# A change to a kernel

A Trainium2 kernel in raw Bass. Each change is traced through the code before it is run; then its result is given, and at the end why.

## The inputs

From the reference program:

~~~python
D_MODEL = 1024
BATCH = 1
SEQ = 256
DEPTH = 2
GRID_W = 64
CTX_LEN = 256
EPS = 1e-6
N_HEADS = 8
HEAD_DIM = 64
V_DIM = 2 * HEAD_DIM
QK_W = N_HEADS * 2 * HEAD_DIM
ATTN_W = N_HEADS * V_DIM
ROPE_HALF = HEAD_DIM // 2
ROPE_BASE = 10000.0
Q_BLOCK = 128
POOL_SIZES = (2, 4, 8, 16)
N_POOL_GROUPS = 4
POOL_W = D_MODEL
POOL_G = POOL_W // N_POOL_GROUPS
CONV_W = D_MODEL
CONV_K = 3
N_BRANCH = 3
N_MOD = 6
N_KEYS = 128
N_EXPERTS = N_KEYS * N_KEYS
PEER_HEADS = 8
PEER_TOPK = 16
PEER_QDIM = 256
PEER_HALF = PEER_QDIM // 2
PEER_CHUNK = 128
Q_OFF = 0
K_OFF = Q_OFF + QK_W
V_OFF = K_OFF + QK_W
POOL_OFF = V_OFF + ATTN_W
CIN_OFF = POOL_OFF + POOL_W
CB_OFF = CIN_OFF + CONV_W
CC_OFF = CB_OFF + CONV_W
GATE_OFF = CC_OFF + CONV_W
IN_W = GATE_OFF + N_BRANCH * D_MODEL
PLE_DIM = 256
MIX_WIDTH = D_MODEL
RET_HEAD_DIM = 128
RET_HEADS = (MIX_WIDTH // 2) // RET_HEAD_DIM
RET_WIDTH = RET_HEADS * RET_HEAD_DIM
MOBA_HEAD_DIM = 128
MOBA_WIDTH = MOBA_HEADS * MOBA_HEAD_DIM
def setup_inputs(seed=0):
    out = dict(first_inputs(seed))
    for name, value in second_inputs(seed + 1).items():
        if name != "x":
            out[name + "_2"] = value
    return out
def setup_inputs(seed=0):
    import zlib
    import numpy as np
    out = dict(_drawn_inputs(seed))
    spreads = {}
    factors = {'q_norm_g': 5.734,
     'k_norm_g': 5.631,
     'lam_vecs': 2.861,
     'attn_norm_g': 4.069,
     'pool_scale': 3.441,
     'norm_g_2': 2.954,
     'ret_norm_g_2': 6.261,
     'q_norm_g_2': 8.0,
     'k_norm_g_2': 8.0,
     'ple_norm_g_2': 15.82}
    for name, (base, spread) in spreads.items():
        noise = np.random.default_rng([zlib.crc32(name.encode()), seed]).standard_normal(out[name].shape)
        drawn = base * np.exp(spread * noise) if base else spread * noise
        out[name] = __import__('jax').numpy.asarray(drawn.astype(out[name].dtype))
    for name, factor in factors.items():
        out[name] = (out[name] * factor).astype(out[name].dtype)
    return out
~~~

## The kernel

This version passes the check below. Parts that the changes do not touch are left out, as marked.

~~~python
import math
from contextlib import ExitStack
import numpy as np
import concourse.bass as bass
from concourse import mybir
F32 = mybir.dt.float32
U32 = mybir.dt.uint32
ALU = mybir.AluOpType
ACT = mybir.ActivationFunctionType
AX_X = mybir.AxisListType.X
P = 128
BANK = 512
D = 1024
KC = D // P
SEQ = 256
# ... lines 16 to 21 left out
N_EXPERTS, N_KEYS = 16384, 128
PEER_HEADS, TOPK = 8, 16
STEPS = 2 * PEER_HEADS
# ... lines 25 to 29 left out
N_BUCKETS, MAX_DISTANCE = 32, 2048
# ... lines 31 to 39 left out
class Signal:
    def __init__(self, sem, counts, step):
        self.sem, self.counts, self.step, self.n = sem, counts, step, 0
    def inc(self, ins, *key):
        self.n += self.step
        ins.then_inc(self.sem, self.step)
        if key:
            self.counts.put(key, self.n)
        return self.n
class Lane:
    def __init__(self, name, e, ops, passed=None):
        self.name, self.e, self.ops = name, e, ops
        self.passed = {} if passed is None else passed
# ... lines 53 to 55 left out
    def inc(self, ins, *key):
        self.last = self.ops.inc(ins, *key)
    def until(self, signal, value):
        if self.passed.get(signal, 0) < value:
            self.e.wait_ge(signal.sem, value)
            self.passed[signal] = value
    def wait_ge(self, of, *key):
        signal = of.ops if isinstance(of, Lane) else of
        self.until(signal, signal.counts.at(key))
# ... lines 65 to 69 left out
    def mark(self, *key):
        self.ops.counts.put(key, max(self.ops.n, 1))
def alone(program):
    for _ in program:
        pass
def together(main, sides):
    def items():
        for first, last, program in sides:
# ... lines 78 to 81 left out
    for slot in main:
# ... lines 83 to 86 left out
class Kernel:
    def __init__(self, nc, ctx, counts, dram):
        self.nc, self.d, self.counts = nc, dram, counts
        def signal(name, step):
            return Signal(ctx.enter_context(nc.semaphore(name)), counts, step)
# ... lines 92 to 95 left out
        self.sp = Lane("sp", nc.sync, signal("sp_ops", 1))
        self.engines = (self.pe, self.act, self.dve, self.pool)
        self.w_in = [signal(f"weights_landed{s}", 16) for s in range(3)]
# ... lines 99 to 106 left out
        self.keys_in = signal("keys_landed", 16)
        self.ahead_in = signal("ahead_landed", 16)
        self.tables_in = signal("tables_landed", 16)
        self.p_in = signal("p_landed", 16)
        self.stored = signal("stored", 16)
        self.mods_out = [signal(f"mods_stored{g}", 16) for g in range(3)]
# ... lines 113 to 129 stand in the diff
        self.ident = sb("ident", P)
        self.rope = sb("rope", 2, 4, 32)
        self.small = sb("small", 640)
        self.tmp2 = sb("tmp2", 4, BANK)
        self.mrow = sb("mrow", BANK)
        self.smallu = sb("smallu", 96, dt=U32)
# ... lines 136 to 142 stand in the diff
    def ba(self, tile):
        return self.big[:, tile, 3 * D:4 * D]
# ... lines 145 to 149 left out
    def load_w(self, sp, s, parts, release, *key):
        if self.w_release[s]:
            sp.wait_ge(self.pe, *self.w_release[s])
        for dst, src in parts[:-1]:
            self.w_in[s].inc(sp.e.dma_start(dst, src))
        self.w_in[s].inc(sp.e.dma_start(*parts[-1]), "w", *key)
        self.w_release[s] = release
    def wk(self, s, kc=KC):
        return self.w[s][:, 0:kc * BANK].rearrange("p (k n) -> p k n", k=kc)
# ... lines 159 to 161 left out
    def linear_load(self, sp, name, c, source, kc=KC, last=0):
        self.load_w(sp, c % 2, [(self.wk(c % 2, kc), source(c))], (name, "mm", c, last), name, c)
    def linear_sp(self, sp, name, chunks, source, kc=KC, last=0):
        for c in range(chunks):
            self.linear_load(sp, name, c, source, kc, last)
    def linear_pe(self, pe, name, lhs, tiles, chunks, out, kc=KC, rows=P, flip=0, guard=None, beside=None):
        nb = len(tiles)
        for c in range(chunks):
            s = c % 2
            pe.wait_ge(self.w_in[s], "w", name, c)
# ... lines 172 to 182 left out
    def transposed_pe(self, pe, name, src, n_tiles, banks=8, ready=None):
        for tile in range(n_tiles):
            if ready:
                ready(tile)
            for half in range(2):
                i = 2 * tile + half
                if i >= banks:
                    pe.wait_ge(self.act, name, "turned", i - banks)
                for j in range(4):
                    ins = pe.e.transpose(self.ps[:, i % banks, j * P:(j + 1) * P], src(tile)[:, (4 * half + j) * P:(4 * half + j + 1) * P],
                                         self.ident[:, :])
                pe.inc(ins, name, "turn", i)
    def transposed_act(self, act, name, n_tiles, dst, banks=8):
        for i in range(2 * n_tiles):
            act.wait_ge(self.pe, name, "turn", i)
            tile, k0 = i // 2, 4 * (i % 2)
# ... lines 199 to 214 left out
    def norm_dve(self, dve, name, tiles, dst, slots, modulated):
        n = len(tiles)
        gain = None
        if slots is not None:
            gain, shift = self.bc[:, slots[0], :], self.bc[:, slots[2], :]
            dve.wait_ge(self.row_in[slots[0]], "row", name, 0)
        if modulated:
            dve.wait_ge(self.row_in[slots[1]], "row", name, 1)
            dve.wait_ge(self.row_in[slots[2]], "row", name, 2)
# ... lines 224 to 237 left out
    def expert_gain_dve(self, dve, name):
        gain = self.bc[:, 3, :]
        for i in range(3):
            dve.wait_ge(self.row_in[3 + i], "row", name, i)
        dve.inc(dve.x.scalar_tensor_tensor(out=gain, in0=self.bc[:, 4, :], scalar=1.0, in1=gain, op0=ALU.add, op1=ALU.mult))
# ... lines 243 to 257 left out
        dve.inc(dve.x.scalar_tensor_tensor(out=out, in0=self.h[:, tile, :], scalar=s, in1=self.bc[:, 3, :], op0=ALU.mult, op1=ALU.mult))
        dve.inc(dve.x.tensor_tensor(out, out, self.bc[:, 5, :], ALU.add), name, "normed", tile)
        if tile:
            dve.mark(name, "normed")
    def start_sp(self, sp):
# ... lines 263 to 266 left out
        for dst, src in [(self.rope[:, :, :, :], d["rope"]), (self.small[:, 312:316], d["mask"]),
                         (self.h[:, 0:2, :], d["x"].rearrange("b (t p) d -> p (b t) d", p=P))]:
            self.start_in.inc(sp.e.dma_start(dst, src))
        self.start_in.inc(sp.e.dma_start(self.h[:, 2:4, :], d["ctx"].rearrange("b (t p) d -> p (b t) d", p=P)), "start")
# ... lines 271 to 283 stand in the diff
        self.c_in.inc(sp.e.dma_start(self.small[:, 32:48].rearrange("p (k s) -> p k s", s=2), self.d["c_cols"]), "c")
        self.bmod_in.inc(sp.e.dma_start(self.ident[:, :], self.d["ident"]))
# ... lines 286 to 290 left out
    def mods_stored(self, sp, l, rows):
        for r in rows:
            for c in (2 * r, 2 * r + 1):
                sp.wait_ge(self.mods_out[(12 * l + c) % 3], "mods", 12 * l + c)
    def mod_pe(self, pe, n):
        cT, slot, bank = self.small[:, 32:48], self.mod_slot[n], 6 + n % 2
        w = self.wk(slot)
        pe.wait_ge(self.w_in[slot], "w", "mod", n)
# ... lines 299 to 310 left out
    def mod_turn_pe(self, pe, n):
        picked = self.ident[0:98, :].rearrange("p (g s) -> p g s", g=4)[:, :, 0:2]
        pe.wait_ge(self.act, "mod copied", n)
        ins = pe.e.matmul(self.ps[:, 6 + n % 2, P:P + 8], self.mrow[0:98, self.mod_place(n)], picked, start=True, stop=True)
        pe.inc(ins, "mod turned", n)
    def mod_out_act(self, act, n):
        l, c, at = n // 12, n % 12, self.mod_place(n)
        act.wait_ge(self.pe, "mod", n)
        if n >= 3:
            if (n - 3) % 12 < 4:
                act.wait_ge(self.pe, "mod turned", n - 3)
# ... lines 322 to 331 left out
    def mod_column_act(self, act, n):
        first = 32 * (n // 12) + 8 * (n % 12)
        act.wait_ge(self.pe, "mod turned", n)
# ... lines 335 to 340 left out
        dve.inc(dve.x.scalar_tensor_tensor(out=scale, in0=scale, scalar=1.0, in1=gain, op0=ALU.add, op1=ALU.mult), "mod gain", l)
# ... lines 342 to 431 left out
    def columns(self, name, l, c):
        return self.d[name][l, c].rearrange("p (k n) -> p k n", n=BANK)
# ... lines 434 to 437 left out
    def project_act(self, act, name, tiles, first, chunks, flip=0, beside=None):
# ... lines 439 to 498 left out
    def gated_sp(self, sp, l, branch, product, beside=None):
# ... lines 500 to 517 left out
    def gated_pe(self, pe, l, branch, tiles, product, beside=None):
# ... lines 519 to 553 left out
    def gated_act(self, act, l, branch, tiles, product, beside=None):
# ... lines 555 to 565 left out
    def gated_dve(self, dve, l, branch, tiles, product, first, scale_row=None, beside=None):
# ... lines 567 to 632 left out
        return dict(e=a[:, 0:1024].rearrange("p (i n) -> p i n", i=2), a=a[:, 1024:1536], aT=a[:, 1536:2048],
                    m=self.small[:, 96 + 8 * s:104 + 8 * s])
# ... lines 635 to 641 left out
        nu, total = len(units), len(units) * N_HEADS // 2
# ... lines 643 to 651 left out
        def scores(n):
            s, q = units[n % nu]
            pe.wait_ge(self.act, *key, "turned", n // nu, s, 1)
            if n >= 4:
                pe.wait_ge(self.act, *key, "o", n - 4)
            qkT = self.att_lane(s)
            for i in range(2):
                half = slice(64 * i, 64 * i + 64)
                ins = pe.e.matmul(self.ps[:, self.att_bank(n) + i, :], qkT[half, 0, q * P:(q + 1) * P], qkT[half, 1, :], start=True, stop=True)
            pe.inc(ins, *key, "scores", n)
# ... lines 662 to 691 left out
        nu, total = len(units), len(units) * N_HEADS // 2
# ... lines 693 to 732 left out
        bank = lambda n: 2 * ((n + 2) % 4)
# ... lines 734 to 744 left out
        key, total = ("att", l), len(units) * N_HEADS // 2
# ... lines 746 to 788 left out
    def residual_dve(self, dve, name, tiles, gate_rows, beside=None):
# ... lines 790 to 802 left out
    def mod_row(self, l, s, base=0):
        return lambda i: self.d["mods"][l, s:s + 1, (base + i) * D:(base + i + 1) * D]
# ... lines 805 to 873 left out
        pe.wait_ge(self.act, f"mT{l}", "turned", 2 * len(tiles) - 1)
# ... lines 875 to 1069 left out
        for turn in range(KC):
# ... lines 1071 to 1077 left out
        xT, place = self.aheadT(), self.ahead_place()
        proj_w, conv_w = self.ahead_w()
        for turn in range(KC):
# ... lines 1081 to 1102 left out
        for turn in range(KC):
# ... lines 1104 to 1126 left out
        for turn in range(KC):
# ... lines 1128 to 1139 left out
            dve.inc(dve.x.tensor_tensor(self.tmp2[:, 2, SEQ:2 * SEQ], y, place[1], ALU.mult), "ahead", "convolved", turn)
    def side_plan(self, name, stages, first, last):
        total = sum(time for _, time, _ in stages)
        plan, at, n = {"emptied": []}, first, 0
        for stage, time, by in stages:
# ... lines 1145 to 1149 left out
    def slot(self, name, stage, share, lag=0):
        at, length, _ = self.plans[name][stage]
# ... lines 1152 to 1155 left out
        use = self.plans[name][stage][2] + n
# ... lines 1157 to 1163 left out
    def side_linear_sp(self, sp, name, stage, chunks, source, slots=(0, 1)):
# ... lines 1165 to 1167 left out
    def side_linear_pe(self, pe, name, stage, chunks, lhs, slots=(0, 1), first=0, n_all=None):
# ... lines 1169 to 1198 left out
    def side_gated_pe(self, pe, name, stage, product, lhs, turned, ready=None):
# ... lines 1200 to 1248 left out
    def side_gated_dve(self, dve, name, stage, product, sg, merged, src, first, scale_row=None):
# ... lines 1250 to 1327 left out
        flat = self.big[:, :, :].rearrange("p a n -> p (a n)")
        early = flat[:, 12288:14336]
        tmp = self.tmp[:, :, :].rearrange("p a b -> p (a b)")
        w1 = self.w[1]
        turned = lambda a: a.rearrange("p (k t) -> p k t", k=KC)
        units = [w1[:, 1024 + 1024 * u:2048 + 1024 * u] for u in range(2)]
        return dict(early=turned(early), q=lambda i: early[:, i * D:(i + 1) * D], k=lambda i: self.big[:, 2 + i, 2 * D:3 * D],
                    v=lambda i: self.big[:, 2 + i, 3 * D:4 * D], xT=turned(self.tmp2[:, :, :].rearrange("p a b -> p (a b)")),
                    merged=[self.merged[:, 2 + i, :] for i in range(2)], sg=[tmp[:, i * BANK:(i + 1) * BANK] for i in range(2)],
                    gate=tmp[:, 1024:1280], y=tmp[:, 1280:1536], z=tmp[:, 1536:1536 + SEQ + 2],
                    convT=lambda k: self.big[:, 2 + k // 4, 2 * D + k % 4 * SEQ:2 * D + (k % 4 + 1) * SEQ], pooled_in=lambda i: self.big[:, 2 + i, 3 * D:4 * D],
                    band=early.rearrange("p (a w t) -> p a w t", a=2, w=4), row=self.bc[:, 5, :], taps=self.small[:, 288:312].rearrange("p (k t) -> p k t", t=3),
# ... lines 1340 to 1469 left out
        cols = lambda head: slice(head * P, (head + 1) * P)
# ... lines 1471 to 1478 left out
        def scores(u):
            head, i = u // 2, u % 2
            bank = self.side_take(pe, name, "att", 3 * head + 1 + i)
            pe.wait_ge(self.act, name, "qk turned", head)
            qkT = v["qkT"][head % 2]
            for a in range(2):
                half = slice(64 * a, 64 * a + 64)
                if a:
                    pe.wait_ge(pe, name, "half", u)
                ins = pe.e.matmul(self.ps[:, bank, a * SEQ:(a + 1) * SEQ], qkT[half, i * P:(i + 1) * P], qkT[half, SEQ:2 * SEQ], start=True, stop=True)
                pe.inc(ins, name, "scores" if a else "half", u)
# ... lines 1490 to 1516 left out
        bank = lambda u: self.side_bank(name, "att", 3 * (u // 2) + 1 + u % 2)
# ... lines 1518 to 1574 left out
        flat = self.xT[:, :, :].rearrange("p k n -> p (k n)")
# ... lines 1576 to 1602 left out
    def pairs(self, part):
        return slice(part % 4 * PART, part % 4 * PART + PART)
    def peer_sp(self, sp, l, stream, row):
        name = f"peer{l}{stream}"
        keys = self.peer_views()["keys"]
        for c in range(4):
            self.load_w(sp, c % 2, [(self.wk(c % 2), self.columns("peer_wq", l, c))], (name, "q", 4 * c + 3), name, c)
            if c == 1:
                sp.wait_ge(self.dve, f"norm2{l}{stream}", "normed")
                self.keys_in.inc(sp.e.dma_start(keys, self.d["keysT"][l]), name, "keys")
                self.load_row(sp, 0, row(5), name, "gate")
# ... lines 1614 to 1618 left out
        ready = (lambda tile: None) if stream else lambda tile: pe.wait_ge(self.dve, f"norm2{l}0", "normed", tile)
        self.transposed_pe(pe, f"{name} xT", lambda t: self.merged[:, t, :], 2, ready=ready)
        pe.wait_ge(self.act, f"{name} xT", "turned", 3)
        def query(i):
            c, g = i // 4, i % 4
            if not g:
                pe.wait_ge(self.w_in[c % 2], "w", name, c)
            if i >= 3:
                pe.wait_ge(self.act, name, "q out", i - 3)
            for k in range(KC):
                ins = pe.e.matmul(self.ps[:, 5 + i % 3, 0:256], self.wk(c % 2)[:, k, g * P:(g + 1) * P], p["xT"][:, k, :],
                                  start=k == 0, stop=k == KC - 1)
            pe.inc(ins, name, "q", i)
        def scores(step):
            tile, head = step // PEER_HEADS, step % PEER_HEADS
            pe.wait_ge(self.act, name, "q out", 2 * head + 1)
            pe.wait_ge(self.keys_in, name, "keys")
            if step:
                pe.wait_ge(self.dve, name, "ranked", step - 1)
            if step >= 2:
                pe.wait_ge(self.dve, name, "diag" if step % 2 else "eidxT", step // 2 - 1)
            for i in range(2):
                g = 2 * head + i
                ins = pe.e.matmul(p["score"][:, i * P:(i + 1) * P], p["qT"][:, tile, g, :], p["keys"][:, g * P:(g + 1) * P], start=True, stop=True)
            pe.inc(ins, name, "scores", step)
# ... lines 1644 to 1661 left out
        for at, (kind, e) in enumerate(self.peer_order()):
# ... lines 1663 to 1688 left out
    def peer_act(self, act, l, stream):
        name, p = f"peer{l}{stream}", self.peer_views()
        self.transposed_act(act, f"{name} xT", 2, p["xT"])
        for i in range(16):
            act.wait_ge(self.pe, name, "q", i)
            act.inc(act.e.copy(p["qT"][:, :, i, :], self.ps[:, 5 + i % 3, 0:256].rearrange("p (t n) -> p t n", t=2)), name, "q out", i)
            if i == 3:
                self.gate_exp_act(act, name, p, 0)
        for at, (kind, e) in enumerate(self.peer_order()):
            yield at
            if kind == "u":
                if e % TOPK == 11 and e // TOPK + 1 < STEPS:
                    self.gate_exp_act(act, name, p, e // TOPK + 1)
                if e % PART == PART - 1:
                    act.wait_ge(self.dve, name, "inner", e // PART)
                    if e >= PART:
                        act.wait_ge(self.pe, name, "weights turned", e // PART - 1)
                    act.inc(act.e.activation(p["g2"], p["g1"], ACT.Tanh), name, "tanh", e // PART)
# ... lines 1707 to 1710 left out
    def top16_dve(self, dve, s, scratch, best, idx):
        dve.inc(dve.x.max(best[:, 0:8], s))
        dve.inc(dve.x.max_index(idx[:, 0:8], best[:, 0:8], s))
        dve.inc(dve.e.match_replace(scratch, best[:, 0:8], s, -3.0e38))
        yield
        dve.inc(dve.x.max(best[:, 8:16], scratch))
        dve.inc(dve.x.max_index(idx[:, 8:16], best[:, 8:16], scratch))
    def route_dve(self, dve, l, name, p, step):
        tile, cols = step // PEER_HEADS, slice(step % PEER_HEADS * TOPK, step % PEER_HEADS * TOPK + TOPK)
# ... lines 1720 to 1781 left out
    def peer_dve(self, dve, l, stream, ahead=False):
        name, p = f"peer{l}{stream}", self.peer_views()
        dve.wait_ge(self.pe, f"{name} xT", "turn", 3)
# ... lines 1785 to 1789 left out
        routing = iter(())
        for at, (kind, e) in enumerate(self.peer_order()):
# ... lines 1792 to 1796 left out
            tile, part, step, k = e // P, e // PART, e // TOPK, e % TOPK
# ... lines 1798 to 1800 left out
            if k == 0:
                if step % 2:
                    dve.wait_ge(self.pe, name, "experts turned", part)
                    if part >= 2:
                        dve.wait_ge(self.pe, name, "sum", 16 * (part - 2) + 15)
                    dve.inc(dve.x.tensor_copy(p["eidxT"][part % 2], p["turnedE"]), name, "eidxT", part)
                alone(routing)
                routing = self.route_dve(dve, l, name, p, step + 1) if step + 1 < STEPS else iter(())
# ... lines 1809 to 1812 left out
            row = p["ring"][:, slot, :]
# ... lines 1814 to 1822 left out
    def peer_pool(self, pool, l, stream):
        name, p = f"peer{l}{stream}", self.peer_views()
        order, ring = self.peer_order(), self.ring_of(l, stream)
        for at, (kind, e) in enumerate(order):
            yield at
            tile, part, slot = e // P, e // PART, at % ring
            if at >= ring:
                before, b = order[at - ring]
                if before == "u":
                    pool.wait_ge(self.dve, name, "dot", b)
                else:
                    pool.wait_ge(self.pe, name, "sum", b // 2)
            if kind == "u":
                if e % TOPK == 0:
                    pool.wait_ge(self.dve, name, "experts", e // TOPK)
                table, index = self.d["u"], p["eidx"][tile][:, e % P:e % P + 1]
            else:
                if e % PART == 0:
                    pool.wait_ge(self.dve, name, "eidxT", part)
                i = 8 * (e % 4) + e % PART // 4
# ... lines 1843 to 1848 stand in the diff
        self.tables_in.inc(sp.e.dma_start(hot, self.d["bucket_hot"]))
        self.tables_in.inc(sp.e.dma_start(rel, self.d["rel_bias_2"]), "buckets")
# ... lines 1851 to 1853 left out
        turned = self.merged[:, 2:4, :]
        for qt in range(2):
            src = bass.AP(self.d["line"].tensor, SEQ - (qt + 1) * P, [[1, P], [BANK, 4], [1, SEQ]])
# ... lines 1857 to 1885 left out
    def second_setup_pool(self, pool):
        b4 = self.bias.rearrange("p (h q k) -> p h q k", h=4, q=2)
        for qt in range(2):
            pool.wait_ge(self.act, "bias", qt, 1)
            pool.inc(pool.e.affine_select(out=b4[:, :, qt, :], in_=b4[:, :, qt, :], compare_op=ALU.is_ge, fill=NEG_INF, base=qt * P,
                                          pattern=[[0, 4], [-1, SEQ]], channel_multiplier=1), "masked", qt)
    def in2_cols(self, c):
        part, turn, s = c // 4, (c % 4) // 2, c % 2
        first = turn * 2048 + part * 1024 + s * BANK
# ... lines 1895 to 1898 left out
    def second_sp(self, sp, i):
# ... lines 1900 to 1905 left out
        else:
            sp.wait_ge(self.dve, "qk ready", 0)
# ... lines 1908 to 2097 left out
    def heads2_act(self, act, i):
        for pair in range(RET_HEADS // 2):
# ... lines 2100 to 2114 left out
            for s in range(2):
                B = 4 * s
# ... lines 2117 to 2128 left out
    def heads2_dve(self, dve, i):
        for pair in range(RET_HEADS // 2):
            key = ("heads", i, pair)
            for s in range(2):
                B, cols = 4 * s, slice(pair * 1024 + s * 512, pair * 1024 + (s + 1) * 512)
                sT, sm = self.w[s][:, 2048:2560], self.w[s][:, 2560:3072]
                mx = self.small[:, 400 + 8 * s:408 + 8 * s]
                dve.wait_ge(self.pe, *key, "scores", s)
# ... lines 2137 to 2173 left out
    def ret_scaled_dve(self, dve, i, pair):
        dve.wait_ge(self.pool, "ret norm", i, pair, "rstd")
        for t in range(2):
            for s in range(2):
                first, n = pair * 256 + s * P, 384 + 4 * pair + 2 * t + s
# ... lines 2179 to 2186 left out
    def program_sp(self):
# ... lines 2188 to 2192 left out
        self.ahead_prep_sp(sp)
        self.peer_sp(sp, 0, 1, self.mod_row(0, 1))
# ... lines 2195 to 2201 stand in the diff
        self.stored.inc(sp.e.dma_start(self.d["out"].rearrange("b (t p) d -> p (b t) d", p=P), self.h[:, 0:2, :]), "out")
        sp.wait_ge(self.stored, "out")
    def program_pe(self):
# ... lines 2205 to 2208 left out
        self.ahead_prep_pe(pe)
        self.after(pe, "ahead ready")
# ... lines 2211 to 2217 stand in the diff
        self.second_pe(pe, 0)
        self.second_pe(pe, 1)
    def program_act(self):
# ... lines 2221 to 2229 left out
        together(self.peer_act(act, 0, 1), [(0, 512, self.ahead_act(act.beside()))])
        self.end(act, "peer01")
# ... lines 2232 to 2238 stand in the diff
        self.second_act(act, 1)
    def program_dve(self):
# ... lines 2241 to 2249 left out
        self.after(dve, "ahead ready")
        self.norm_dve(dve, "norm201", [2, 3], xn, (3, 4, 5), True)
        together(self.peer_dve(dve, 0, 1, True), [(0, 512, self.ahead_dve(dve.beside()))])
# ... lines 2253 to 2259 stand in the diff
    def program_pool(self):
# ... lines 2261 to 2267 left out
        self.norm_pool(pool, "norm201", 2)
# ... lines 2269 to 2275 stand in the diff
        self.second_pool(pool, 1)
# ... lines 2277 to 2288 left out
def tables():
# ... lines 2290 to 2294 left out
    pos = np.arange(SEQ)
# ... lines 2296 to 2315 left out
    half = N_BUCKETS // 2
# ... lines 2317 to 2323 left out
def host_arrays(inputs):
    a = {n: np.ascontiguousarray(inputs[n]) for n in DIRECT}
    for n in BY_COLUMNS:
        w = np.asarray(inputs[n])
        L, k, cols = w.shape
# ... lines 2329 to 2336 left out
    a["c_cols"] = np.ascontiguousarray(c.reshape(2, KC, P).transpose(2, 1, 0))
    a["norm1_cols"] = np.ascontiguousarray(np.asarray(a["norm1_g"]).reshape(2 * KC, P).T)
    a["conv_w"] = np.ascontiguousarray(np.asarray(inputs["conv_w"]).reshape(L, 3, KC, P).transpose(0, 3, 2, 1))
# ... lines 2340 to 2345 stand in the diff
    return a
def program(nc, arrays, known):
    dram = {n: nc.dram_tensor(f"in_{n}", a.shape, mybir.dt.from_np(a.dtype), kind="ExternalInput").ap() for n, a in arrays.items()}
    dram["mods"] = nc.dram_tensor("mods", (2, 2, 6 * D), F32).ap()
    dram["ahead"] = nc.dram_tensor("ahead", (NT, P, 4 * D), F32).ap()
    dram["ahead_conv"] = nc.dram_tensor("ahead_conv", (KC, P, SEQ), F32).ap()
    dram["line"] = nc.dram_tensor("line", (4, BANK), F32).ap()
    dram["out"] = nc.dram_tensor("out_0", (1, SEQ, D), F32, kind="ExternalOutput").ap()
# ... lines 2354 to 2367 left out
~~~

## The check

Each version is built for the chip and then run in the instruction-level simulator with its race detector on. The run must end, and the outputs must be finite and agree with the reference within bounds. A version can fail by a data race, a semaphore race, a deadlock, NaN or inf, wrong values, a read of memory that it has not written, or a refusal by the build. The simulator fills memory that was never written with NaN and refuses most reads of bytes that still belong to an earlier tile.

## Change 1, to the kernel above

~~~diff
--- before.py
+++ after.py
@@ -113,17 +113,20 @@
         self.proj_out = signal("proj_stored", 16)
         self.conv_out_sem = signal("conv_stored", 16)
         self.gathered = [signal(f"gathered{s}", 16) for s in range(RING)]
+        self.streamed = [signal(f"streamed{s}", 16) for s in range(9)]
+        self.gate_in = signal("expert_gate_landed", 16)
         self.w_release, self.mod_slot = [None, None, None], {}
         self.plans, self.beside_call = {}, {}
         self.slots = {ring: {row: at % ring for at, row in enumerate(self.peer_order())} for ring in (RING, RING_BESIDE)}
         def sb(name, *shape, dt=F32):
             return ctx.enter_context(nc.sbuf_tensor(name, [P, *shape], dt))
         self.h = sb("h", 4, D)
-        self.xT = sb("xT", KC, BANK)
+        self.arena = sb("arena", 24 * D)
+        self.xT = self.arena[:, 0:4 * D].rearrange("p (k n) -> p k n", k=KC)
+        self.bb = self.arena[:, 4 * D:8 * D]
+        self.big = self.arena[:, 8 * D:24 * D].rearrange("p (a n) -> p a n", a=4)
         self.w = [sb(f"w{s}", KC * BANK) for s in range(2)]
-        self.big = sb("big", 4, 4 * D)
         self.merged = sb("merged", 4, D)
-        self.bb = sb("bb", 16 * 256)
         self.bc = sb("bc", 6, D)
         self.w.append(self.bc[:, 0:4, :].rearrange("p a b -> p (a b)"))
         self.tmp = sb("tmp", 4, BANK)
@@ -136,7 +139,8 @@
         self.ps = ctx.enter_context(nc.psum_tensor("ps", [P, 8, BANK], F32))
         self.minus_half = self.small[:, 0:1]
         self.root_2_pi = self.small[:, 1:2]
-        self.iota = self.small[:, 48:64]
+        self.keys_iota = sb("keys_iota", N_KEYS)
+        self.iota = self.keys_iota[:, 0:TOPK]
         self.mcol = self.small[:, 320:384]
     def side_lanes(self):
         return [e.beside() for e in (self.pe, self.act, self.dve, self.pool, self.sp)]
@@ -271,13 +275,14 @@
         self.mod_load(sp, 2, 2)
         self.mod_load(sp, 3, 1)
     def start_pool(self, pool):
-        pool.inc(pool.e.iota(self.smallu[:, 64:80], pattern=[[1, TOPK]], base=0, channel_multiplier=0), "iota")
+        numbers = self.arena[:, 0:N_KEYS].bitcast(U32)
+        pool.inc(pool.e.iota(numbers, pattern=[[1, N_KEYS]], base=0, channel_multiplier=0), "iota")
     def start_dve(self, dve):
         dve.inc(dve.e.memset(self.minus_half, -0.5))
         dve.inc(dve.e.memset(self.root_2_pi, ROOT))
         dve.inc(dve.e.memset(self.ps[:, 6:8, 0:P], 0.0))
         dve.wait_ge(self.pool, "iota")
-        dve.inc(dve.e.tensor_copy(self.iota, self.smallu[:, 64:80]))
+        dve.inc(dve.e.tensor_copy(self.keys_iota[:, :], self.arena[:, 0:N_KEYS].bitcast(U32)))
     def mod_place(self, n):
         return slice((1 + n % 3) * P, (2 + n % 3) * P)
     def mods_start_sp(self, sp):
@@ -1843,6 +1848,352 @@
                 table, index = self.d["v"], p["eidxT"][part % 2][:, i:i + 1]
             ins = pool.e.indirect_dma_start(p["ring"][:, slot, :], None, table, bass.IndirectOffsetOnAxis(index, 0))
             self.gathered[slot].inc(ins, name, kind, e)
+    def dense_views(self, l, stream):
+        flat = self.arena
+        pairs = lambda first: [flat[:, first + P * t:first + P * (t + 1)] for t in range(2)]
+        low, late = self.dense_first(l, stream)
+        held = self.bc[:, 3, 0:768].rearrange("p (i t) -> p i t", i=3)
+        hot = lambda first: flat[:, first:first + BANK].rearrange("p (i k j) -> p i k j", i=2, k=TOPK)
+        slots = [self.bc[:, 0, :], self.bc[:, 1, :], self.bc[:, 2, :], flat[:, 3 * D:4 * D], flat[:, 0:D], flat[:, D:2 * D], self.bc[:, 4, :]]
+        if (l, stream) == (0, 1):
+            slots += [self.tmp[:, 2 * a:2 * a + 2, :].rearrange("p a b -> p (a b)") for a in range(2)]
+        if (l, stream) == (1, 0):
+            slots += [self.h[:, 2 + a, :] for a in range(2)]
+        return dict(picked=flat[:, 0:512].rearrange("p (t i k) -> p t i k", t=2, i=2), top=pairs(512), gates=pairs(768), cand=flat[:, 1024:1280],
+                    cand2=flat[:, 1280:1536], hot=hot(1536), hot2=hot(2048), s2=flat[:, 2560:2816], best=flat[:, 2816:2848],
+                    idxf=flat[:, 2848:2880], ab=flat[:, 2880:2912], pos2=flat[:, 2912:2944].bitcast(U32), sums=flat[:, 2944:2960],
+                    idx=self.smallu[:, 0:32], pos=self.smallu[:, 32:48], low=low, late=late, held=held, slots=slots,
+                    keys=self.bc[:, 3:5, :].rearrange("p a b -> p (a b)"), qT=self.bb.rearrange("p (t g n) -> p t g n", t=2, g=16),
+                    xT=self.merged[:, 0:2, :].rearrange("p a b -> p (a b)").rearrange("p (k t) -> p k t", k=KC),
+                    score=[self.ps[:, 2 + a, 0:256] for a in range(2)],
+                    hots=[self.bc[:, 1 + a, 0:768] for a in range(2)])
+    def dense_first(self, l, stream):
+        return (8, True) if (l, stream) == (0, 0) else (32, False)
+    def dense_unit(self, l, stream, i1):
+        low, late = self.dense_first(l, stream)
+        if i1 >= 64:
+            return 8 + i1 - 64
+        return low + i1
+    def dense_slab(self, unit, n=1):
+        return self.arena[:, 256 * unit:256 * (unit + n)]
+    def dense_items(self, l, stream):
+        low, late = self.dense_first(l, stream)
+        early = list(range(24, 64)) if late else list(range(64))
+        items, at = [], 0
+        for step in range(STEPS):
+            items.append(("scores", step, 0.3))
+            until = len(early) * (step + 1) // STEPS
+            for r in range(4):
+                items.append(("route", step, 2.0))
+                upto = at + (until - at + 3 - r) // (4 - r)
+                items += [("u", i, 0.05) for i in early[at:upto]]
+                at = upto
+        items += [("turn", 0, 0.5), ("turn", 1, 1.5)]
+        u = lambda i: ("u", i, 1.73)
+        v = lambda i: ("v", i, 1.73)
+        def groups(chunk, beside, time):
+            out, done = [], 0
+            for n in range(64):
+                out.append(("group", (chunk, n), time))
+                upto = len(beside) * (n + 1) // 64
+                out += beside[done:upto]
+                done = upto
+            return out
+        if late:
+            items += [u(i) for i in range(24)]
+            items += groups(0, [], 1.3)
+            for i in range(64):
+                items += [v(i), u(64 + i)]
+            items += groups(1, [], 1.3)
+        else:
+            items += groups(0, [u(i) for i in range(64, 88)], 0.65)
+            for i in range(40):
+                items += [v(i), u(88 + i)]
+            items += groups(1, [v(i) for i in range(40, 64)], 0.65)
+        items += [v(i) for i in range(64, 128)]
+        total = sum(time for _, _, time in items)
+        out, now = [], 0
+        for kind, n, time in items:
+            out.append((512 * now / total, kind, n))
+            now += time
+        return out
+    def dense_stream(self, l, stream):
+        items, p = self.dense_items(l, stream), self.dense_views(l, stream)
+        first = [k for at, k, n in items if k in ("turn", "u", "v")].index("turn")
+        after = [0, 6, 4, 5] + list(range(7, len(p["slots"])))
+        out, held, k = [], {}, 0
+        for at, kind, n in items:
+            if kind in ("u", "v"):
+                slot = k % 4 if k < first else after[(k - first) % len(after)]
+                out.append((kind, n, slot, held.get(slot)))
+                held[slot] = (kind, n, at)
+                k += 1
+        return out
+    def dense_slots(self, l, stream):
+        return {(kind, n): slot for kind, n, slot, _ in self.dense_stream(l, stream)}
+    def dense_sp(self, sp, l, stream):
+        name = f"peer{l}{stream}"
+        for c in range(4):
+            self.load_w(sp, c % 2, [(self.wk(c % 2), self.columns("peer_wq", l, c))], (name, "q", 4 * c + 3), name, c)
+            if c == 1:
+                sp.wait_ge(self.dve, f"norm2{l}{stream}", "normed")
+                self.keys_in.inc(sp.e.dma_start(self.dense_views(l, stream)["keys"], self.d["keysT"][l]), name, "keys")
+    def dense_pool(self, pool, l, stream):
+        name, p = f"peer{l}{stream}", self.dense_views(l, stream)
+        pool.wait_ge(self.dve, f"norm2{l}{stream}", "normed")
+        turned = False
+        for kind, n, slot, before in self.dense_stream(l, stream):
+            if before is not None:
+                yield before[2]
+                pool.wait_ge(self.pe, name, before[0], before[1])
+            elif slot in (4, 5, 6):
+                pool.wait_ge(self.pe, name, "indices turned", 1)
+            src = self.d["uT"][l * N_KEYS + n, :, :] if kind == "u" else self.d["v"][l * N_EXPERTS + n * N_KEYS:l * N_EXPERTS + (n + 1) * N_KEYS, :]
+            self.streamed[slot].inc(pool.e.dma_start(p["slots"][slot], src), name, "landed", kind, n)
+        self.mods_stored(pool, l, [5])
+        pool.wait_ge(self.dve, name, "hots", 1, 63)
+        row = self.mod_row(l, stream)(5)
+        self.gate_in.inc(pool.e.dma_start(self.bc[:, 3, :], row.broadcast_to((P, D))), name, "gate")
+    def dense_hid(self, n, early):
+        return self.ps[:, n % 2, 0:256] if early else self.ps[:, 4, 0:256]
+    def dense_group(self, chunk, n):
+        return self.ps[:, 4, 0:256] if chunk else self.ps[:, 2 + n % 2, 0:256]
+    def dense_pe(self, pe, l, stream):
+        name, p = f"peer{l}{stream}", self.dense_views(l, stream)
+        slots, items = self.dense_slots(l, stream), self.dense_items(l, stream)
+        if stream:
+            pe.wait_ge(self.dve, f"norm2{l}{stream}", "normed")
+        ready = (lambda tile: None) if stream else lambda tile: pe.wait_ge(self.dve, f"norm2{l}0", "normed", tile)
+        self.transposed_pe(pe, f"{name} xT", lambda t: self.merged[:, t, :], 2, ready=ready)
+        pe.wait_ge(self.act, f"{name} xT", "turned", 3)
+        def query(i):
+            c, g = i // 4, i % 4
+            if not g:
+                pe.wait_ge(self.w_in[c % 2], "w", name, c)
+            if i >= 3:
+                pe.wait_ge(self.act, name, "q out", i - 3)
+            for k in range(KC):
+                ins = pe.e.matmul(self.ps[:, 5 + i % 3, 0:256], self.wk(c % 2)[:, k, g * P:(g + 1) * P], p["xT"][:, k, :],
+                                  start=k == 0, stop=k == KC - 1)
+            pe.inc(ins, name, "q", i)
+        def scores(step):
+            tile, head = step // PEER_HEADS, step % PEER_HEADS
+            pe.wait_ge(self.act, name, "q out", 2 * head + 1)
+            pe.wait_ge(self.keys_in, name, "keys")
+            if step >= 2:
+                pe.wait_ge(self.dve, name, "ranked", step - 2)
+            for i in range(2):
+                g = 2 * head + i
+                ins = pe.e.matmul(p["score"][step % 2][:, i * P:(i + 1) * P], p["qT"][:, tile, g, :], p["keys"][:, g * P:(g + 1) * P],
+                                  start=True, stop=True)
+            pe.inc(ins, name, "scores", step)
+        for i in range(2):
+            query(i)
+        scores(0)
+        for i in range(2, 6):
+            query(i)
+        scores(1)
+        for i in range(6, 16):
+            query(i)
+        users, early, n_early, passed = [], True, 0, []
+        first_v = next(n for _, kind, n in items if kind == "v")
+        last_v = [n for _, kind, n in items if kind == "v"][-1]
+        for at, kind, n in items:
+            yield at
+            if kind == "scores" and 1 <= n < STEPS - 1:
+                scores(n + 1)
+            elif kind == "u":
+                pe.wait_ge(self.streamed[slots["u", n]], name, "landed", "u", n)
+                back = 2 if early else 1
+                if len(users) >= back:
+                    pe.wait_ge(self.act, name, "hid", users[-back])
+                w = p["slots"][slots["u", n]].rearrange("p (k n) -> p k n", k=KC)
+                hid = self.dense_hid(len(users), early)
+                for k in range(KC):
+                    ins = pe.e.matmul(hid, w[:, k, :], p["xT"][:, k, :], start=k == 0, stop=k == KC - 1)
+                pe.inc(ins, name, "u", n)
+                users.append(n)
+            elif kind == "turn":
+                pe.wait_ge(self.dve, name, "gates", n)
+                pe.wait_ge(self.dve, name, "ranked", STEPS - 2 + n)
+                for i in range(3):
+                    src = p["gates"][n] if i == 2 else p["picked"][:, n, i, :]
+                    ins = pe.e.transpose(self.ps[:, 2 + n, i * P:(i + 1) * P], src, self.ident[:, :])
+                pe.inc(ins, name, "indices turned", n)
+            elif kind == "group":
+                chunk, g = n
+                pe.wait_ge(self.dve, name, "hots", chunk, g)
+                if chunk:
+                    if g:
+                        pe.wait_ge(self.dve, name, "weights", 1, g - 1)
+                    else:
+                        pe.wait_ge(self.act, name, "hid", users[-1])
+                elif g >= 2:
+                    pe.wait_ge(self.dve, name, "weights", 0, g - 2)
+                else:
+                    pe.wait_ge(self.act, name, "indices", 1)
+                out, hots = self.dense_group(chunk, g), p["hots"][g % 2]
+                for j in range(4):
+                    ins = pe.e.matmul(out[:, 64 * j:64 * j + 64], hots[:, P * j:P * j + P], hots[:, BANK + 64 * j:BANK + 64 * j + 64], start=True, stop=True)
+                pe.inc(ins, name, "group", chunk, g)
+            elif kind == "v":
+                if n == first_v:
+                    early = False
+                    pe.wait_ge(self.act, name, "hid", users[-1])
+                pe.wait_ge(self.dve, name, "weights", n // 64, 63)
+                pe.wait_ge(self.streamed[slots["v", n]], name, "landed", "v", n)
+                w = self.dense_slab(self.dense_unit(l, stream, n))
+                for tile in range(2):
+                    for half in range(2):
+                        ins = pe.e.matmul(self.ps[:, 2 * tile + half, :], w[:, tile * P:(tile + 1) * P],
+                                          p["slots"][slots["v", n]][:, half * BANK:(half + 1) * BANK], start=n == first_v, stop=n == last_v)
+                pe.inc(ins, name, "v", n)
+    def dense_act(self, act, l, stream):
+        name, p = f"peer{l}{stream}", self.dense_views(l, stream)
+        act.wait_ge(self.pe, f"{name} xT", "turn", 3)
+        for i in range(4):
+            tile, k0 = i // 2, 4 * (i % 2)
+            act.inc(act.e.copy(p["xT"][:, k0:k0 + 4, tile * P:(tile + 1) * P],
+                               self.ps[:, i, :].rearrange("p (k t) -> p k t", k=4)), f"{name} xT", "turned", i)
+        for i in range(16):
+            act.wait_ge(self.pe, name, "q", i)
+            act.inc(act.e.copy(p["qT"][:, :, i, :], self.ps[:, 5 + i % 3, 0:256].rearrange("p (t n) -> p t n", t=2)), name, "q out", i)
+        n_u, early = 0, True
+        first_v = next(n for _, kind, n in self.dense_items(l, stream) if kind == "v")
+        for at, kind, n in self.dense_items(l, stream):
+            yield at
+            if kind == "u":
+                unit = self.dense_unit(l, stream, n)
+                act.wait_ge(self.pe, name, "u", n)
+                if n >= 64:
+                    under = unit - p["low"]
+                    if 0 <= under < 64:
+                        act.wait_ge(self.pe, name, "v", under)
+                if unit < 32:
+                    act.wait_ge(self.pe, name, "indices turned", 1)
+                func = ACT.Copy if p["late"] and unit >= 32 and n < 64 else ACT.Gelu_apprx_tanh
+                act.inc(act.e.activation(self.dense_slab(unit), self.dense_hid(n_u, early), func), name, "hid", n)
+                n_u += 1
+            elif kind == "route" and n in (PEER_HEADS, STEPS - 1):
+                pass
+            elif kind == "scores" and n == PEER_HEADS + 1:
+                self.dense_exp_act(act, name, p, 0)
+            elif kind == "turn":
+                if n == 0:
+                    self.dense_exp_act(act, name, p, 1)
+                act.wait_ge(self.pe, name, "indices turned", n)
+                act.inc(act.e.copy(p["held"][:, :, n * P:(n + 1) * P], self.ps[:, 2 + n, 0:3 * P].rearrange("p (i t) -> p i t", i=3)), name, "indices", n)
+                if n and p["late"]:
+                    for q in range(10):
+                        slab = self.dense_slab(32 + 4 * q, 4)
+                        act.inc(act.x.activation(slab, slab, ACT.Gelu_apprx_tanh))
+            elif kind == "v" and n == first_v:
+                early = False
+            if kind == "group" and n == (0, 0):
+                act.mark(name, "gelus")
+    def dense_exp_act(self, act, name, p, tile):
+        act.wait_ge(self.dve, name, "shifted", tile)
+        act.inc(act.e.activation(p["gates"][tile], p["gates"][tile], ACT.Exp), name, "gate exps", tile)
+    def dense_route_dve(self, dve, name, p, step):
+        tile, cols = step // PEER_HEADS, slice(step % PEER_HEADS * TOPK, step % PEER_HEADS * TOPK + TOPK)
+        dve.wait_ge(self.pe, name, "scores", step)
+        for i in range(2):
+            yield from self.top16_dve(dve, p["score"][step % 2][:, i * P:(i + 1) * P], p["s2"][:, i * P:(i + 1) * P], p["best"][:, 16 * i:16 * i + 16],
+                                      p["idx"][:, 16 * i:16 * i + 16])
+            if i:
+                dve.mark(name, "ranked", step)
+            yield
+        dve.inc(dve.x.tensor_copy(p["idxf"], p["idx"]))
+        c3 = p["cand"].rearrange("p (a b) -> p a b", a=TOPK)
+        dve.inc(dve.x.tensor_tensor(c3, p["best"][:, 0:16].unsqueeze(2).broadcast_to((P, 16, 16)),
+                                    p["best"][:, 16:32].unsqueeze(1).broadcast_to((P, 16, 16)), ALU.add))
+        yield
+        yield from self.top16_dve(dve, p["cand"], p["cand2"], p["top"][tile][:, cols], p["pos"])
+        yield
+        dve.inc(dve.x.tensor_scalar(p["pos2"][:, 0:16], p["pos"], 4, None, ALU.logical_shift_right))
+        dve.inc(dve.x.tensor_scalar(p["pos2"][:, 16:32], p["pos"], 15, None, ALU.bitwise_and))
+        dve.inc(dve.x.tensor_copy(p["ab"], p["pos2"]))
+        yield
+        ab4 = p["ab"].rearrange("p (i k) -> p i k", i=2).unsqueeze(3).broadcast_to((P, 2, TOPK, TOPK))
+        io4 = self.iota.unsqueeze(1).unsqueeze(1).broadcast_to((P, 2, TOPK, TOPK))
+        ix4 = p["idxf"].rearrange("p (i j) -> p i j", i=2).unsqueeze(2).broadcast_to((P, 2, TOPK, TOPK))
+        dve.inc(dve.x.tensor_tensor(p["hot"], ab4, io4, ALU.is_equal))
+        dve.inc(dve.x.tensor_tensor(p["hot2"], p["hot"], ix4, ALU.mult))
+        yield
+        dve.inc(dve.x.reduce_sum(p["picked"][:, tile, :, cols], p["hot2"], AX_X), name, "experts", step)
+    def dense_shift_dve(self, dve, name, p, tile):
+        top = p["top"][tile].rearrange("p (h k) -> p h k", k=TOPK)
+        gates = p["gates"][tile].rearrange("p (h k) -> p h k", k=TOPK)
+        dve.inc(dve.x.tensor_tensor(gates, top, top[:, :, 0:1].broadcast_to((P, PEER_HEADS, TOPK)), ALU.subtract), name, "shifted", tile)
+    def dense_gates_dve(self, dve, name, p, tile):
+        gates = p["gates"][tile].rearrange("p (h k) -> p h k", k=TOPK)
+        sums = p["sums"][:, 8 * tile:8 * tile + 8]
+        dve.wait_ge(self.act, name, "gate exps", tile)
+        dve.inc(dve.x.reduce_sum(sums, gates, AX_X))
+        dve.inc(dve.x.reciprocal(sums, sums))
+        dve.inc(dve.x.tensor_tensor(gates, gates, sums.unsqueeze(2).broadcast_to((P, PEER_HEADS, TOPK)), ALU.mult), name, "gates", tile)
+    def dense_hots_dve(self, dve, name, p, chunk, g):
+        hots = p["hots"][g % 2]
+        if chunk or g >= 2:
+            dve.wait_ge(self.pe, name, "group", *((chunk, g - 2) if g >= 2 else (0, 62 + g)))
+        for j in range(4):
+            t = 4 * g + j
+            i1, i2, gate = (p["held"][:, i, t:t + 1] for i in range(3))
+            dve.e.tensor_scalar(hots[:, P * j:P * j + P], self.keys_iota[:, :], i2, gate, ALU.is_equal, ALU.mult)
+            ins = dve.e.tensor_scalar(hots[:, BANK + 64 * j:BANK + 64 * j + 64], self.keys_iota[:, 64 * chunk:64 * chunk + 64], i1, None, ALU.is_equal)
+        dve.inc(ins, name, "hots", chunk, g)
+    def dense_weights_dve(self, dve, l, stream, name, p, chunk, g):
+        if g == 0:
+            dve.wait_ge(self.act, name, "gelus")
+            users = [n for _, kind, n in self.dense_items(l, stream) if kind == "u" and n // 64 == chunk]
+            dve.wait_ge(self.act, name, "hid", users[-1])
+        unit = self.dense_unit(l, stream, 64 * chunk)
+        w = self.dense_slab(unit, 64).rearrange("p (c t) -> p t c", t=256)[:, 4 * g:4 * g + 4, :]
+        dve.wait_ge(self.pe, name, "group", chunk, g)
+        dve.inc(dve.e.tensor_tensor(w, self.dense_group(chunk, g).rearrange("p (t c) -> p t c", t=4), w, ALU.mult), name, "weights", chunk, g)
+    def dense_dve(self, dve, l, stream, ahead=False):
+        name, p = f"peer{l}{stream}", self.dense_views(l, stream)
+        dve.wait_ge(self.pe, f"{name} xT", "turn", 3)
+        if ahead:
+            dve.inc(dve.x.memset(self.bc[:, 5, BANK:BANK + SEQ + 2], 0.0))
+        routing, pending = iter(()), None
+        for at, kind, n in self.dense_items(l, stream):
+            yield at
+            if kind == "scores":
+                alone(routing)
+                if n == PEER_HEADS:
+                    self.dense_shift_dve(dve, name, p, 0)
+                if n == PEER_HEADS + 2:
+                    self.dense_gates_dve(dve, name, p, 0)
+                routing = self.dense_route_dve(dve, name, p, n)
+            elif kind == "route":
+                for _ in range(2):
+                    next(routing, None)
+            elif kind == "turn" and n == 0:
+                alone(routing)
+                self.dense_shift_dve(dve, name, p, 1)
+                self.dense_gates_dve(dve, name, p, 1)
+            elif kind == "turn":
+                dve.wait_ge(self.act, name, "indices", 1)
+            elif kind == "group":
+                chunk, g = n
+                if g == 0:
+                    for a in range(2):
+                        self.dense_hots_dve(dve, name, p, chunk, a)
+                self.dense_weights_dve(dve, l, stream, name, p, chunk, g)
+                if g + 2 < 64:
+                    self.dense_hots_dve(dve, name, p, chunk, g + 2)
+        dve.wait_ge(self.gate_in, name, "gate")
+        dve.wait_ge(self.pe, name, "v", [n for _, kind, n in self.dense_items(l, stream) if kind == "v"][-1])
+        for tile in range(2):
+            for half in range(2):
+                cols, t = slice(half * BANK, (half + 1) * BANK), self.bc[:, 1 + tile, half * BANK:(half + 1) * BANK]
+                dve.inc(dve.e.tensor_tensor(t, self.ps[:, 2 * tile + half, :], self.bc[:, 3, cols], ALU.mult))
+        for tile in range(2):
+            for half in range(2):
+                cols, t = slice(half * BANK, (half + 1) * BANK), self.bc[:, 1 + tile, half * BANK:(half + 1) * BANK]
+                hh = self.h[:, 2 * stream + tile, cols]
+                dve.inc(dve.x.tensor_tensor(hh, hh, t, ALU.add))
     def bias_sp(self, sp):
         hot, rel = self.tmp[0:N_BUCKETS, 2, :], self.small[0:N_BUCKETS, 32:36]
         self.after(sp, "attended1")
@@ -2195,7 +2546,7 @@
         alone(self.ahead_sp(sp))
         self.layer1_sp(sp)
         self.bias_sp(sp)
-        self.peer_sp(sp, 1, 0, self.mod_row(1, 0))
+        self.dense_sp(sp, 1, 0)
         self.second_sp(sp, 0)
         self.second_sp(sp, 1)
         sp.wait_ge(self.dve, "end", "second1", "dve")
@@ -2211,7 +2562,7 @@
         together(self.peer_pe(pe, 0, 1), [(0, 512, self.ahead_pe(pe.beside()))])
         self.end(pe, "peer01")
         self.layer1_pe(pe)
-        alone(self.peer_pe(pe, 1, 0))
+        alone(self.dense_pe(pe, 1, 0))
         self.end(pe, "peer10")
         self.second_setup_pe(pe)
         pe.wait_ge(self.act, "bias", 1, 1)
@@ -2232,7 +2583,7 @@
         self.layer1_act(act)
         self.after(act, "mixed1")
         act.wait_ge(self.stored, "line stored")
-        alone(self.peer_act(act, 1, 0))
+        alone(self.dense_act(act, 1, 0))
         self.end(act, "peer10")
         self.second_setup_act(act)
         self.second_act(act, 0)
@@ -2253,7 +2604,7 @@
         self.end(dve, "peer01")
         self.layer1_dve(dve)
         self.after(dve, "mixed1")
-        alone(self.peer_dve(dve, 1, 0))
+        alone(self.dense_dve(dve, 1, 0))
         self.end(dve, "peer10")
         self.second_dve(dve, 0)
         self.second_dve(dve, 1)
@@ -2269,7 +2620,7 @@
         alone(self.peer_pool(pool, 0, 1))
         self.end(pool, "peer01")
         self.layer1_pool(pool)
-        alone(self.peer_pool(pool, 1, 0))
+        alone(self.dense_pool(pool, 1, 0))
         self.end(pool, "peer10")
         self.second_setup_pool(pool)
         self.second_pool(pool, 0)
@@ -2340,6 +2691,8 @@
     keys = np.asarray(inputs["peer_keys"]).reshape(L, 2 * PEER_HEADS, N_KEYS, P)
     a["keysT"] = np.ascontiguousarray(keys.transpose(0, 3, 1, 2)).reshape(L, P, -1)
     a["u"] = np.ascontiguousarray(inputs["peer_u"]).reshape(L * N_EXPERTS, D)
+    u = np.asarray(inputs["peer_u"]).reshape(L, N_KEYS, N_KEYS, KC, P).transpose(0, 1, 4, 3, 2)
+    a["uT"] = np.ascontiguousarray(u).reshape(L * N_KEYS, P, D)
     a["v"] = np.ascontiguousarray(inputs["peer_v"]).reshape(L * N_EXPERTS, D)
     a["pT"] = np.ascontiguousarray(np.asarray(inputs["p_2"])[:, 0].transpose(0, 2, 1))
     a.update(tables())
~~~

### Trace

1. Diff, in order.
   - Signals: nine `streamed` and one `gate_in`.
   - `xT`, `bb` and `big` become views of `arena` (24·D fp32).
   - `keys_iota` (128) replaces `small[:, 48:64]`; the start iota passes through `arena[:, 0:128]`.
   - `dense_*` methods replace `peer_*` for (1, 0). They use arena, bc, h[2:4], merged[0:2], smallu and PSUM banks 0 to 7.
   - Five program calls are swapped, and the host adds `uT`.

2. SBUF space. Words: h 4096, arena 24576, w 8192, merged 4096, bc 6144, tmp 2048, ident 128, rope 256, small 640, tmp2 2048, mrow 512, smallu 96, keys_iota 128. The sum is 52960 words, or 211840 bytes. The Trainium skill's SBUF page gives 224 KiB less 16 KiB of scratch, about 212992 bytes. It fits with about 1,200 to spare.

3. Arena views. xT is words 0..4095, bb 4096..8191, big 8192..24575; widths equal the old ones. The slices stay contiguous, so `p k n -> p (k n)` still merges. The start iota writes words 0..127 as U32; DVE waits "iota" and copies all 128 into `keys_iota`. Every later reader of `self.iota` reads bytes written there. The first layer's writer of xT is among left-out lines.

4. Slab units for (1, 0): low=32, late=False. n=0..63 give units 32..95, and 95 ends at word 24576, the arena's end. n=64..127 give units 8..71. Does u(88+i) overwrite a live slab? Unit 32+i has `under`=i, and ACT waits PE "v", i. For n=88 that is v(0), for n=127 v(39). Units 8..31 have no earlier slab, but cover routing scratch, slot 3 and qT; ACT waits "indices turned", 1. PE reached that after all scores and pre-turn u's, and after DVE "gates", 1, which follows all routing. Closed.

5. Stream slots. Pre-turn k=0..63 use slots 0..3; afterwards the order is [0,6,4,5,7,8]. k=64 takes slot 0 and waits PE "u", 60. k=65 takes slot 6 (bc4, upper keys) and waits "indices turned", 1; slots 4 and 5 (words 0..2047: picked, top, gates, cand, hot) wait the same. Slots 7 and 8 are h[2], h[3] with no first wait of their own, but pool waited norm210 "normed" at entry and k=68 comes after "indices turned". A reuse waits PE consumption, and PE waited "landed", so each semaphore has one DMA in flight. That satisfies the DMA page's rule of one semaphore per in-flight slot.

6. Do hots in bc1, bc2 collide with slots 1, 2? Their last users are u 61 and u 62, before the turn on PE. DVE writes hots only after ACT "indices", 1, which waits PE "indices turned", 1. `held` in bc3 covers keys; all scores precede turn 0 on PE. No collision.

7. PSUM early. Transposes use banks 0..3 and PE waits "turned", 3. Queries use 5..7 with a back-wait of 3. Scores alternate banks 2 and 3: step 2 waits "ranked", 0, step 15 waits "ranked", 13. Turn 0 reuses bank 2 after "ranked", 14; turn 1 bank 3 after "ranked", 15. Hids alternate banks 0 and 1 with back-wait 2.

8. PSUM late. Chunk 0 groups use banks 2, 3: g=0,1 wait "indices", 1; g=2 waits "weights", 0, 0; g=63 waits "weights", 0, 61. First v waits the last hid (u 87) and "weights", 0, 63, so banks 0..3 are free; `start` is true only for n=0, once per bank. Late hids use bank 4: u 88 after hid 87, u 89 after hid 88. Chunk 1 g=0 waits hid 127, later g waits "weights", 1, g-1. No group touches banks 0..3 during v accumulation, so no first_mm clears a partial sum.

9. Deadlock. PE scores(n+1) sits at item n and waits "ranked", n-1, which DVE finished before `alone(routing)`. ACT exp 0 at scores 9 needs "shifted", 0, issued by DVE at scores 8; DVE gates 0 comes at scores 10. At turn 0, DVE shifts and ACT exps, then DVE gates. Groups: DVE issues hots 0, 1, then weights 0 after group 0, then hots 2. PE group 2 needs both. At chunk 1, hots 0 and 1 wait groups (0, 62) and (0, 63). Weights wait hid 127, already issued. No cycle appears.

10. Values. `uT` row n is [d in chunk, k, i2], so hid is [i2, token]. `held` rows are i1, i2, gate by (head, k). The lhsT is gate·onehot(i2), rhs onehot(i1) of the chunk; output is [i2, 64 i1] per token, four tokens in 256 columns. The slab view `(c t) -> p t c` matches. v rows n·128..n·128+127 match i2 on partitions. Every one of 128 u's and v's appears once: 64, 24 and 40; 40, 24 and 64.

11. xT aliases merged[0:2], the transposes' source. Can ACT overwrite an unread tile? `act.wait_ge(..., "turn", 3)` precedes all four copies. Closed.

12. DVE neighbours. The eight `tensor_scalar` of a hots group carry one increment on the last; the PSUM page calls the VectorE queue strict FIFO, and none reads another's output. Weights use `dve.e`, reading ACT and PE data behind waits. Final products use `dve.e` on independent pieces; the h adds use `dve.x`.

13. Gate row. Pool waits the mods stores and "hots", 1, 63, the last reader of `held`, then writes bc3; DVE waits `gate_in`. bc1 and bc2 receive products after PE v 127, past every group.

14. What `second_sp` loads early, perhaps into bc while slots live there, is in left-out lines; so is any wait on an old peer10 key. `Gelu_apprx_tanh` is new in the printed code. The skill's ScalarE page names a gelu_apprx_tanh table set.

15. Weighing. The printed code shows ordered reuse, complete counts and matching indices. The riskiest new access is ACT's write of unit 32+i over a chunk 0 slab, closed by `act.wait_ge(self.pe, name, "u", n)`, since PE issues v(i) before u(88+i). Remaining doubt lies with unseen prefetches and the tight space. The forecast is a pass.

Verdict before the run: it passes the check (chance of passing: 75 in 100).

### Result

The version passed the check.

## Why change 1 passed

A near version failed with a data race:

~~~text
PsumBankConflict: PSUM bank conflict (core 0): PE WRITE(ps) and the earlier DVE READ(ps) both use PSUM bank 2, partitions 0-31, and nothing orders them: the earlier instruction is DVE instruction #3106 and engine PE is only synchronized with DVE instructions through #3085.
Prior Instruction I-16974 : DVE MatchReplace out=[dt.float32@arena_set+2688:[[24576, 128], [1, 128]]] in=[dt.float32@arena_set+2832:[[24576, 128], [1, 8]], dt.float32@ps_set+1152:[[4096, 128], [1, 128]]] imm_value=-3e+38  update:S[dve_ops]++1
[cut]
~~~

From that version to this one:

~~~diff
--- before.py
+++ after.py
@@ -2016,4 +2016,5 @@
             elif kind == "turn":
                 pe.wait_ge(self.dve, name, "gates", n)
+                pe.wait_ge(self.dve, name, "ranked", STEPS - 2 + n)
                 for i in range(3):
                     src = p["gates"][n] if i == 2 else p["picked"][:, n, i, :]
~~~

At turn 0, PE transposes the indices into `self.ps[:, 2 + n, i * P:(i + 1) * P]`, which is bank 2. Even routing steps read their scores from that bank, and the last is step 14. The wait on "gates", 0 does not cover it: `dense_gates_dve` for tile 0 is issued at the item `n == PEER_HEADS + 2`, step 10. The wait inside `scores(15)` reaches only "ranked", 13. The line `pe.wait_ge(self.dve, name, "ranked", STEPS - 2 + n)` closes the gap. With n = 0 it waits for step 14, whose mark follows both `top16_dve` calls that read the scores.

The near version lacks exactly this line. Its message names PE WRITE against DVE MatchReplace I-16974, which reads `ps_set+1152`. That is bank 2 (words 1024 to 1535) plus 128, the i = 1 half of `p["score"][0]`, and it writes 2688 = 2560 + 128, the same half of `s2`. Step 14 is the likely step. The bound #3085 is likely "ranked", 13.

Turn 1 has cover anyway, since "gates", 1 is issued after `alone(routing)`. The PSUM page gives the rule: two engines may not be in one bank and quadrant together. Other reuses hold by waits such as `act.wait_ge(self.pe, name, "u", n)`.

The trace in hindsight. Step 7 decided it: "Turn 0 reuses bank 2 after "ranked", 14; turn 1 bank 3 after "ranked", 15" is the ordering whose removal gives the near version's conflict. It did not say that "gates", 0 alone falls short. The counts recompute: 52960 words, 211840 bytes, about 1,200 spare; 128 u's and 128 v's; eight `tensor_scalar` per hots group. Steps 3, 5 and 14 rested partly on left-out lines: other users of xT, of h[2:4], and `second_sp` prefetches. The pass settles those, and the tight space, for the build and the simulator only; a chip was not run.

To carry over. When a transpose or matmul newly reuses a PSUM bank that alternate loop steps were reading, find the last step on that bank and check that a wait covers its final read, since a wait for a result issued several steps earlier does not.
